# A change to a kernel

A Trainium2 kernel in Tile. Each change is traced through the code before it is run; then its result is given, and at the end why.

## The inputs

From the reference program:

~~~python
D_MODEL = 2048
BATCH = 1
SEQ = 256
DEPTH = 1
D_MIX = 2 * D_MODEL
D_ATTN = D_MODEL // 1
D_SSM = D_MIX - D_ATTN
N_HEADS = 16
HEAD_DIM = D_ATTN // N_HEADS
N_KV_HEADS = 4
Q_PER_KV = N_HEADS // N_KV_HEADS
KV_DIM = N_KV_HEADS * HEAD_DIM
CMP_LEN = 32
CMP_STRIDE = 16
CMP_HIDDEN = 256
SEL_BLOCK = 64
N_SEL = 16
WINDOW = 512
Q_BLOCK = 128
SSM_HEAD_DIM = 64
SSM_HEADS = D_SSM // SSM_HEAD_DIM
SSM_GROUPS = 4
SSM_STATE = 128
SSM_CONV = 4
SSM_CHUNK = 256
D_CONV_CH = D_SSM + 2 * SSM_GROUPS * SSM_STATE
D_FF = 5632
FFN_CONV = 3
IN_SIZES = (D_SSM, D_CONV_CH, SSM_HEADS, D_ATTN, KV_DIM, KV_DIM, KV_DIM, KV_DIM, KV_DIM, KV_DIM, 3 * N_HEADS)
D_IN = D_SSM + D_CONV_CH + SSM_HEADS + D_ATTN + 6 * KV_DIM + 3 * N_HEADS
NORM_EPS = 1e-6
NEG_INF = -1e30
FORCE_SCORE = 1e4
kernel_name = 'hymba_ssd_nsa_convffn_block'
_drawn_inputs = setup_inputs
def setup_inputs(seed: int = 0) -> dict:
    key = jax.random.key(seed)
    ks = jax.random.split(key, 24)
    nrm = lambda k, shape, s: jax.random.normal(k, shape, jnp.float32) * s
    gain = lambda k, shape: 1.0 + 0.02 * jax.random.normal(k, shape, jnp.float32)
    dt0 = jnp.exp(jax.random.uniform(ks[5], (DEPTH, SSM_HEADS), jnp.float32, np.log(1e-3), np.log(1e-1)))
    return {
        'x': nrm(ks[0], (BATCH, SEQ, D_MODEL), 1.0),
        'mix_norm_w': gain(ks[1], (DEPTH, D_MODEL)),
        'w_in': nrm(ks[2], (DEPTH, D_MODEL, D_IN), D_MODEL ** -0.5),
        'ssm_conv_w': nrm(ks[3], (DEPTH, SSM_CONV, D_CONV_CH), SSM_CONV ** -0.5),
        'ssm_conv_b': nrm(ks[4], (DEPTH, D_CONV_CH), 0.01),
        'ssm_dt_bias': dt0 + jnp.log(-jnp.expm1(-dt0)),
        'ssm_a_log': jnp.log(jax.random.uniform(ks[6], (DEPTH, SSM_HEADS), jnp.float32, 1.0, 16.0)),
        'ssm_d': 1.0 + 0.1 * jax.random.normal(ks[7], (DEPTH, SSM_HEADS), jnp.float32),
        'ssm_norm_w': gain(ks[8], (DEPTH, D_SSM)),
        'cmp_pos_k': nrm(ks[9], (DEPTH, CMP_LEN, HEAD_DIM), 0.1),
        'cmp_w1_k': nrm(ks[10], (DEPTH, CMP_LEN * HEAD_DIM, CMP_HIDDEN), (CMP_LEN * HEAD_DIM) ** -0.5),
        'cmp_w2_k': nrm(ks[11], (DEPTH, CMP_HIDDEN, HEAD_DIM), CMP_HIDDEN ** -0.5),
        'cmp_pos_v': nrm(ks[12], (DEPTH, CMP_LEN, HEAD_DIM), 0.1),
        'cmp_w1_v': nrm(ks[13], (DEPTH, CMP_LEN * HEAD_DIM, CMP_HIDDEN), (CMP_LEN * HEAD_DIM) ** -0.5),
        'cmp_w2_v': nrm(ks[14], (DEPTH, CMP_HIDDEN, HEAD_DIM), CMP_HIDDEN ** -0.5),
        'attn_norm_w': gain(ks[15], (DEPTH, D_ATTN)),
        'w_out': nrm(ks[16], (DEPTH, D_MIX, D_MODEL), D_MIX ** -0.5),
        'ffn_norm_w': gain(ks[17], (DEPTH, D_MODEL)),
        'w_up': nrm(ks[18], (DEPTH, D_MODEL, 2 * D_FF), D_MODEL ** -0.5),
        'ffn_conv_w': nrm(ks[19], (DEPTH, FFN_CONV, 2 * D_FF), FFN_CONV ** -0.5),
        'ffn_conv_b': nrm(ks[20], (DEPTH, 2 * D_FF), 0.01),
        'w_down': nrm(ks[21], (DEPTH, D_FF, D_MODEL), D_FF ** -0.5),
        'final_norm_w': gain(ks[22], (D_MODEL,)),
    }
def setup_inputs(seed=0):
    import zlib
    import numpy as np
    out = dict(_drawn_inputs(seed))
    spreads = {}
    factors = {'ssm_conv_b': 7.616,
     'ssm_norm_w': 5.418,
     'cmp_pos_k': 8.0,
     'attn_norm_w': 5.035,
     'ffn_norm_w': 4.984,
     'ffn_conv_b': 8.0,
     'final_norm_w': 2.827}
    for name, (base, spread) in spreads.items():
        noise = np.random.default_rng([zlib.crc32(name.encode()), seed]).standard_normal(out[name].shape)
        drawn = base * np.exp(spread * noise) if base else spread * noise
        out[name] = __import__('jax').numpy.asarray(drawn.astype(out[name].dtype))
    for name, factor in factors.items():
        out[name] = (out[name] * factor).astype(out[name].dtype)
    return out
~~~

## The kernel

This version passes the check below. Parts that the changes do not touch are left out, as marked.

~~~python
import math
from collections import deque
from contextlib import ExitStack
import concourse.bass as bass
import concourse.tile as tile
from concourse import mybir
from concourse.masks import make_identity
from concourse._compat import with_exitstack
F32 = mybir.dt.float32
F32R = mybir.dt.float32r
AF = mybir.ActivationFunctionType
ALU = mybir.AluOpType
AX = mybir.AxisListType
P = 128
D = 2048
L = 256
NT = 2
DFF = 5632
NK = D // P
NH = 16
NG = 4
NCMP = 15
NHID = 256
NSH = 32
EPS = 1e-6
AHEAD, LOADS, FIRST_LOADS, WARM = 3, 7, 3, 22
RAWS, SPLITS, LATE = 4, 4, 4
R_SSM = 1.5
RATE = {"b": 2, "c": 2, "dt": 2, "x": 2, "ck": 1, "cv": 1, "q": 1.45, "z": 1.45}
PLAN = "b0 b1 c0 c1 x0 dt x1 x2 x3 x4 x5 x6 x7 kc0 kc1 vc0 vc1 ks0+ks1|ck vs kw0+kw1|cv vw " \
       "q0 q1 q2 q3 z0 z1 q4 q5 z2 z3 q6 q7 z4 z5 z6 z7"
NEG = -1e30
SCALE = 128 ** -0.5
C_Z, C_XS, C_B, C_C, C_DT, C_Q = 0, 2048, 4096, 4608, 5120, 5152
C_KC, C_VC, C_KS, C_VS, C_KW, C_VW, C_GL = 7200, 7712, 8224, 8736, 9248, 9760, 10272
# ... lines 36 to 42 left out
):
    nc = tc.nc
    x, out = x[0], out[0]
    w_in, w_out, w_up, w_down = w_in[0], w_out[0], w_up[0], w_down[0]
    const = ctx.enter_context(tc.tile_pool(name="const", bufs=1))
    gp = ctx.enter_context(tc.tile_pool(name="gp", bufs=1))
    stage = ctx.enter_context(tc.tile_pool(name="stage", bufs=3))
    tmp = ctx.enter_context(tc.tile_pool(name="tmp", bufs=2))
    mmp = ctx.enter_context(tc.tile_pool(name="mmp", bufs=4, space=bass.MemoryType.PSUM))
    auxp = ctx.enter_context(tc.tile_pool(name="auxp", bufs=4, space=bass.MemoryType.PSUM))
    dram = ctx.enter_context(tc.tile_pool(name="dram", bufs=1, space=bass.MemoryType.DRAM))
    def big(slot, shape, dtype, name):
        return gp.tile(shape, dtype, tag=f"G{slot}", name=name)
    def wide(slot, shape, dtype, name):
        return gp.tile(shape, dtype, tag=f"H{slot}", name=name)
    def mm_bank():
        return mmp.tile([P, 512], F32, tag="mm", name="mm")
    def aux_bank():
        return auxp.tile([P, 512], F32, tag="aux", name="aux")
    def t256(tag, bufs=2):
        return tmp.tile([P, L], F32, tag=tag, name=tag, bufs=bufs)
    class Pinned:
        def __init__(self, eng):
            self.eng = eng
        def __getattr__(self, name):
            fn = getattr(self.eng, name)
            if not pin:
                return fn
            return lambda *a, **kw: tc.keep_in_program_order(fn(*a, **kw))
    pin = []
    V, A, T = Pinned(nc.vector), Pinned(nc.scalar), nc.tensor
    def split(hi, lo, src):
        A.activation(hi, src, AF.Copy)
        V.tensor_tensor(lo, src, hi.bitcast(F32), op=ALU.subtract)
    def split_scaled(hi, lo, src, col):
        A.activation(hi, src, AF.Copy, scale=col)
        V.scalar_tensor_tensor(lo, src, col, hi.bitcast(F32), op0=ALU.mult, op1=ALU.subtract)
    xin = []
    for t in range(NT):
        for hf in range(2):
# ... lines 83 to 87 left out
    ident = const.tile([P, P], F32, name="ident")
    make_identity(nc, ident)
    sqrt_set = const.tile([P, 1], F32, name="sqrt_set")
    V.memset(sqrt_set, 1.0)
    eps_t = const.tile([P, 1], F32, name="eps_t")
    V.memset(eps_t, EPS)
    tri = const.tile([P, P], F32, name="tri")
    nc.gpsimd.memset(tri, 1.0)
    nc.gpsimd.affine_select(tri, tri, pattern=[[1, P]], compare_op=ALU.is_ge, fill=0.0, base=0, channel_multiplier=-1)
    t31 = const.tile([P, 1], F32, name="t31")
# ... lines 98 to 100 left out
    for t in range(NT):
        ns = t + 1
        d_ = const.tile([P, 16 + 256 * ns], F32, name=f"dm{t}")
# ... lines 104 to 111 left out
    ones = const.tile([P, 1], F32, name="ones")
    nc.gpsimd.memset(ones, 1.0)
    def load_sqrt(src):
        A.activation(sqrt_set, src, AF.Sqrt)
    load_sqrt(sqrt_set)
    def rsqrt_parts(ssq, n, name, more=None):
        v = const.tile([P, n], F32, name=f"{name}_v")
        r = const.tile([P, n], F32, name=f"{name}_r")
        q = const.tile([P, n], F32, name=f"{name}_q")
        A.activation(r, ssq, AF.Sqrt, bias=eps_t if more is None else more, scale=1.0 / D)
        V.tensor_scalar(v, ssq, 1.0 / D, EPS if more is None else more, op0=ALU.mult, op1=ALU.add)
        V.reciprocal(r, r)
        if n == 1:
            V.scalar_tensor_tensor(q, r, v, r, op0=ALU.mult, op1=ALU.mult)
        else:
            V.tensor_tensor(q, r, r, op=ALU.mult)
            V.tensor_tensor(q, q, v, op=ALU.mult)
        V.tensor_scalar(q, q, -0.5, 1.5, op0=ALU.mult, op1=ALU.add)
        return r, q
    def rsqrt_mean(ssq, n, name):
        r, q = rsqrt_parts(ssq, n, name)
        V.tensor_tensor(r, r, q, op=ALU.mult)
        return r
    hc = [wide(i, [P, 4, 2, L], F32R, f"hcat{i}") for i in range(4)]
    hcat = lambda k: hc[k // 4][:, k % 4]
    mixc = const.tile([P, NK], F32, name="mixc")
    def norm_x():
        ps = aux_bank()
# ... lines 140 to 144 left out
        parts = []
        for t in range(NT):
            part = const.tile([P, 3], F32, name=f"xsq{t}")
# ... lines 148 to 155 left out
        for t in range(NT):
            tot = const.tile([P, 1], F32, name=f"xss{t}")
# ... lines 158 to 162 left out
    def split_x(ks):
        for k in ks:
            ps = aux_bank()
            c = (k % 8) * P
            for t in range(NT):
                T.transpose(ps[:, t * P:(t + 1) * P], xin[2 * t + k // 8][:, c:c + P], ident)
            split_scaled(hcat(k)[:, 0], hcat(k)[:, 1], ps[:, 0:256], mixc[:, k:k + 1])
    prm = const.tile([P, 584], F32, name="prm")
    O_CW, O_CB, O_SN, O_AN, O_FN, O_PK, O_PV, O_FW, O_FB = 0, 96, 120, 136, 152, 168, 200, 232, 496
    pcol = lambda i: prm[:, i:i + 1]
    dtb = const.tile([NSH, 1], F32, name="dtb")
    nA = const.tile([NSH, 1], F32, name="nA")
    drow = const.tile([P, NSH], F32, name="drow")
    dcol = const.tile([P, NK], F32, name="dcol")
# ... lines 177 to 179 left out
        def prow(srcs):
            pt = big(24 + len(prow_specs), [P, P], F32, f"prow{len(prow_specs)}")
            r = 0
            for s_ in srcs:
                nc.sync.dma_start(pt[r:r + s_.shape[0], :], s_)
                r += s_.shape[0]
            prow_specs.append((pt, r))
# ... lines 187 to 208 left out
    steps = []
    aux = deque()
    def tick(n):
        while n > 0 and aux:
            try:
                next(aux[0])
                n -= 1
            except StopIteration:
                aux.popleft()
    def drain():
        while aux:
            tick(1)
    def exhaust(gen):
        for _ in gen:
            pass
    def capture(fn, *a, **kw):
        k = len(steps)
        fn(*a, **kw)
        sub = steps[k:]
        del steps[k:]
        return sub
    def interleave(a, b):
        for s_, t_ in zip(a, b):
            steps.extend((s_, t_))
    class Step:
        pass
    def add_chunk(pieces, nk, ncol, mm, post=None, ticks=2, pre=None):
        kh = nk // 2
        for hf in range(2):
            s = Step()
            def load(hf=hf, s=s):
                raw = stage.tile([P, 1024], F32, tag="raw", name="raw", bufs=RAWS)
                s.raw = raw[:, :kh * ncol].rearrange("p (k c) -> p k c", k=kh)
                for dst, src in pieces(s.raw, hf * kh, kh):
                    nc.sync.dma_start(dst, src)
            def prep_hi(s=s):
                hi = stage.tile([P, 1024], F32R, tag="hi", name="whi", bufs=SPLITS)
                hv = hi[:, :kh * ncol].rearrange("p (k c) -> p k c", k=kh)
                A.activation(hv, s.raw, AF.Copy)
                s.w = [hv]
            def prep_lo(s=s):
                lo = stage.tile([P, 1024], F32R, tag="lo", name="wlo", bufs=SPLITS)
                lv = lo[:, :kh * ncol].rearrange("p (k c) -> p k c", k=kh)
                V.tensor_tensor(lv, s.raw, s.w[0].bitcast(F32), op=ALU.subtract)
                s.w.append(lv)
# ... lines 254 to 260 left out
            steps.append(s)
    def chan_pair(src, k_of, evac, nk=NK, ticks=2, pre=None):
        st = {}
        for kk in range(0, nk, 8):
            def mm(hf, w, kk=kk):
                hv, lv = w
                if kk == 0 and hf == 0:
                    st["ps"] = [mm_bank(), mm_bank()]
                ks = [(kl, kk + hf * 4 + kl) for kl in range(4)]
                for kl, k in ks:
                    for c in range(2):
                        T.matmul(st["ps"][c], hv[:, kl, c * P:(c + 1) * P], k_of(k), start=(k == 0), stop=False)
                for c in range(2):
                    for kl, k in ks:
                        T.matmul(st["ps"][c][:, 256:512], lv[:, kl, c * P:(c + 1) * P], k_of(k)[:, 0, :],
                                 start=False, stop=(k == nk - 1))
            def post():
                for c in range(2):
                    evac(c, st["ps"][c])
            add_chunk(lambda rv, k0, n, kk=kk: [(rv, src[(kk + k0) * P:(kk + k0 + n) * P, :].rearrange("(k p) c -> p k c", p=P))],
                      8, 256, mm, post if kk + 8 == nk else None, ticks, pre if kk == 0 else None)
    def join(ps, scale=None, out_=None):
        rt = t256("rt")
        u = t256("u") if out_ is None else out_
        if scale is None:
            A.activation(rt, ps[:, 256:512], AF.Copy)
            V.tensor_tensor(u, ps[:, 0:256], rt, op=ALU.add)
        else:
            A.activation(rt, ps[:, 256:512], AF.Copy, scale=scale)
            V.scalar_tensor_tensor(u, ps[:, 0:256], scale, rt, op0=ALU.mult, op1=ALU.add)
        return u
    def tok_group(src, nk, act, evac, ticks=2):
        st = {}
        for kk in range(0, nk, 4):
            def mm(hf, w, kk=kk, ts=range(NT)):
                hv, lv = w
                if kk == 0 and hf == 0:
                    st["ps"] = [mm_bank() for _ in range(NT)]
                ks = [(kl, kk + hf * 2 + kl) for kl in range(2)]
                for t in ts:
                    for kl, k in ks:
                        for hl in range(2):
                            T.matmul(st["ps"][t], act(k)[:, hl, t * P:(t + 1) * P], hv[:, kl],
                                     start=(k == 0 and hl == 0), stop=False)
                for t in ts:
                    for kl, k in ks:
                        T.matmul(st["ps"][t], act(k)[:, 0, t * P:(t + 1) * P], lv[:, kl],
                                 start=False, stop=(k == nk - 1))
            def post():
                for t in range(NT):
                    evac(t, st["ps"][t])
            add_chunk(lambda rv, k0, n, kk=kk: [(rv, src[(kk + k0) * P:(kk + k0 + n) * P, :].rearrange("(k p) c -> p k c", p=P))],
                      4, 512, mm, post if kk + 4 >= nk else None, ticks)
        return st
    tokp = const.tile([P, NT, 112], F32, name="tokp")
# ... lines 316 to 318 left out
    acum_d = dram.tile([NSH, L], F32, name="acum_d")
    def dt_softplus(t80):
        dw = big(31, [NSH, 4, L], F32, "dtw")
        xb, m, z2, p_ = (dw[:, i] for i in range(4))
# ... lines 323 to 326 left out
        V.tensor_scalar(m, xb, 0.0, None, op0=ALU.max)
        A.activation(e, xb, AF.Abs)
        yield
        A.activation(e, e, AF.Exp, scale=-1.0)
        A.activation(nA, nA, AF.Exp)
        V.tensor_scalar(nA, nA, -1.0, None, op0=ALU.mult)
        V.tensor_scalar(z2, e, 2.0, None, op0=ALU.add)
        V.reciprocal(z2, z2)
        V.tensor_tensor(e, e, z2, op=ALU.mult)
        V.tensor_tensor(z2, e, e, op=ALU.mult)
# ... lines 337 to 344 left out
        V.scalar_tensor_tensor(p_, p_, 1.0, e, op0=ALU.add, op1=ALU.mult)
        V.scalar_tensor_tensor(m, p_, 2.0, m, op0=ALU.mult, op1=ALU.add)
        V.tensor_scalar(xb, m, nA, None, op0=ALU.mult)
        V.tensor_tensor_scan(e, ones_r, xb, 0.0, op0=ALU.mult, op1=ALU.add)
        A.dma_start(acum_d, e)
        yield
        ps = aux_bank()
# ... lines 352 to 360 left out
        V.tensor_scalar(gates, gates, 1.0, None, op0=ALU.add)
# ... lines 362 to 364 left out
    dst = {}
    def dt_mm(hf, w):
        hv, lv = w
        if hf == 0:
            dst["ps"] = mm_bank()
        for kl in range(8):
            k = hf * 8 + kl
            T.matmul(dst["ps"][0:80], hv[:, kl], hcat(k), start=(k == 0), stop=False)
            T.matmul(dst["ps"][0:80, 256:512], lv[:, kl], hcat(k)[:, 0], start=False, stop=(k == NK - 1))
    def dt_post():
        ps = dst["ps"]
        rt, u = t256("rt"), big(33, [P, L], F32, "t80")
        A.activation(rt[0:80], ps[0:80, 256:512], AF.Copy)
        V.tensor_tensor(u[0:80], ps[0:80, 0:256], rt[0:80], op=ALU.add)
        aux.append(dt_softplus(u))
    def dt_job():
        add_chunk(lambda rv, k0, n: [(rv[:, :, 0:32], w_in[k0 * P:(k0 + n) * P, C_DT:C_DT + 32].rearrange("(k p) c -> p k c", p=P)),
                              (rv[:, :, 32:80], w_in[k0 * P:(k0 + n) * P, C_GL:C_GL + 48].rearrange("(k p) c -> p k c", p=P))],
                  16, 80, dt_mm, dt_post)
    def conv_ssm(ps, i):
        u = join(ps)
        acc = t256("acc")
        A.activation(acc, u, AF.Identity, bias=pcol(O_CB + i), scale=pcol(O_CW + 72 + i))
        for j in range(1, 4):
            V.scalar_tensor_tensor(acc[:, j:], u[:, :L - j], pcol(O_CW + (3 - j) * 24 + i), acc[:, j:],
                                   op0=ALU.mult, op1=ALU.add)
        return acc
# ... lines 392 to 396 left out
        for st in range(2):
# ... lines 398 to 408 left out
    def bc_evac(which, g0):
        def evac(c, ps):
            g = g0 + c
            acc = conv_ssm(ps, 16 + which * 4 + g)
            A.activation(acc, acc, AF.Silu)
            split(bc[g][:, which, 0], bc[g][:, which, 1], acc)
            if which == 1:
                aux.append(cb_group(g))
        return evac
    xs = []
    xdt = []
    def make_xdt(i):
        xd = big(16 + i, [P, NT, 512], F32, f"xdt{i}")
        xdt.append(xd)
        for t in range(NT):
            ps = aux_bank()
            for j in range(4):
                T.transpose(ps[:, j * P:(j + 1) * P], xs[i][:, j, t * P:(t + 1) * P], ident)
            V.tensor_tensor(xd[:, t].rearrange("p (h e) -> p h e", e=64), ps.rearrange("p (h e) -> p h e", e=64),
                            dt_tok(t)[:, 8 * i:8 * i + 8].unsqueeze(2).to_broadcast([P, 8, 64]), op=ALU.mult)
            yield
# ... lines 430 to 467 left out
    blk_gen, kv_done, cmp_done = [], [], []
    def xs_evac(pr):
        def evac(c, ps):
            i = pr * 2 + c
            acc = conv_ssm(ps, i)
            if i % 4 == 0:
                xs.append(big(8 + i // 4, [P, 4, L], F32, f"xs{i // 4}"))
            A.activation(xs[i // 4][:, i % 4], acc, AF.Silu)
            if i % 4 == 3:
                ssm_gens.append(make_xdt(i // 4))
                aux.append(ssm_gens[-1])
            if i == 15:
                ssm_gens.append(ssm_heads())
                aux.append(ssm_gens[-1])
# ... lines 482 to 486 left out
    def kc_evac(which, g0):
        def evac(c, ps):
            g = g0 + c
            if g == 0:
                kcv[which] = big(31 + which, [P, NG, L], F32, f"kcv{which}")
            join(ps, out_=kcv[which][:, g])
            if g == 3:
                kv_done.append(which)
                if which == 0 or 0 in cmp_done:
                    queue_blocks(which)
        return evac
    blk = [None] * 4
    def queue_blocks(which):
        blk_gen.append(blocks(which))
        aux.appendleft(blk_gen[which])
    def blocks(which):
        pos = O_PK if which == 0 else O_PV
        kv = kcv[which].rearrange("p g (m b) -> p b g m", b=16)
        for qd in range(4):
            bt = big(12 + qd, [P, 8, 2, 60], F32R, f"blk{which}{qd}")
            blk[qd] = bt
            bf = tmp.tile([P, 512], F32, tag="w512", name="blkf", bufs=1)[:, 0:480].rearrange("p (b r) -> p b r", b=8)
# ... lines 509 to 514 left out
    def kx_evac(b, g0):
        def evac(c, ps):
            g = g0 + c
            if kcat[g] is None:
                kt = big(20 + g, [P, 2, 528], F32R, f"kcat{g}")
                V.memset(kt[:, :, 15:16].bitcast(F32), 0.0)
                kcat[g] = kt
            u = join(ps).rearrange("p (s k) -> p s k", s=2)
            dv_ = [kcat[g][:, hl, 16:528].rearrange("p (s b k) -> p s b k", s=2, b=2)[:, :, b] for hl in range(2)]
            split(dv_[0], dv_[1], u)
        return evac
    def cmp_job(which, w1, ticks):
        st = {}
        w1v = w1[0].rearrange("(o d) c -> d o c", d=P)
        for qd in range(4):
            def mm(hf, w, qd=qd):
                hv, lv = w
                if qd == 0 and hf == 0:
                    st["ps"] = aux_bank()
                for i in range(4):
                    pos = qd * 8 + hf * 4 + i
                    b_ = blk[qd][:, hf * 4 + i]
                    if pos == 0:
                        T.matmul(st["ps"][0:120, 0:256], b_, hv[:, i], start=True, stop=False)
                    T.matmul(st["ps"][0:60, 0:256], b_[:, 0], lv[:, i], start=False, stop=False)
                    if pos > 0:
                        T.matmul(st["ps"][0:120, 0:256], b_, hv[:, i], start=False, stop=(pos == 31))
            def post():
                aux.appendleft(cmp_tail(which, st["ps"]))
                cmp_done.append(which)
                if which == 0 and 1 in kv_done:
                    queue_blocks(1)
            add_chunk(lambda rv, k0, n, qd=qd: [(rv, w1v[:, qd * 8 + k0:qd * 8 + k0 + n, :])], 8, 256, mm,
                      post if qd == 3 else None, ticks, (lambda: exhaust(blk_gen[which])) if qd == 0 else None)
    def thrice(v):
        return v.unsqueeze(2).to_broadcast([P, v.shape[1], 3, NCMP])
    def places(v):
        return v.rearrange("p a (i k) -> p a i k", i=3)[:, :, :, 0:NCMP]
    def cmp_tail(which, ps1):
        w2 = tmp.tile([P, 2, P], F32, tag="w2", name="w2", bufs=1)
# ... lines 555 to 558 left out
        ps = aux_bank()
# ... lines 560 to 562 left out
        rt = t256("rt")[:, 0:120].rearrange("p (j r) -> p j r", j=2)
# ... lines 564 to 577 left out
        ps = aux_bank()
# ... lines 579 to 597 left out
    def v_evac(b):
        def evac(t, ps):
            if b == 0 and t == 0:
                for g_ in ssm_gens:
                    exhaust(g_)
            vt = big(16 + 2 * b + t, [P, 2, 512], F32R, f"v{b}{t}")
            split(vt[:, 0], vt[:, 1], ps)
            vv[b, t] = vt
        return evac
# ... lines 607 to 610 left out
    def attention(g):
# ... lines 612 to 614 left out
        nm = [tmp.tile([P, 4, 3], F32, tag=f"nm{t}", name=f"nm{t}", bufs=1) for t in range(NT)]
        sm = [tmp.tile([P, 4, 3], F32, tag=f"sm{t}", name=f"sm{t}", bufs=1) for t in range(NT)]
        slope = [2.0 ** (-0.5 * (4 * g + h + 1)) for h in range(4)]
        def scores(t, h):
            qh = q[h // 2][:, h % 2, :, t * P:(t + 1) * P]
            dstp = p0[:, h] if t == 0 else p1[h // 2][:, h % 2]
            for lo_, n in ((0, 272), (272, 256))[:t + 1]:
                ps = aux_bank()
                kh, kl = kcat[g][:, 0, lo_:lo_ + n], kcat[g][:, 1, lo_:lo_ + n]
                T.matmul(ps[:, :n], qh[:, 0], kh, start=True, stop=False)
                T.matmul(ps[:, :n], qh[:, 0], kl, start=False, stop=False)
                T.matmul(ps[:, :n], qh[:, 1], kh, start=False, stop=True)
                V.scalar_tensor_tensor(dstp[:, lo_:lo_ + n], dm[t][:, lo_:lo_ + n], slope[h], ps[:, :n],
                                       op0=ALU.mult, op1=ALU.add)
        def stats(t, pt, hs):
            n = len(hs)
            o_ = nm[t][:, hs[0]:hs[0] + n]
            V.tensor_reduce(o_[:, :, 0], pt[:, :, 0:16], axis=AX.X, op=ALU.max, negate=True)
            if t == 0:
                V.tensor_reduce(o_[:, :, 1:3], pt[:, :, 16:272].rearrange("p h (b k) -> p h b k", b=2),
                                axis=AX.X, op=ALU.max, negate=True)
            else:
                for i in range(n):
                    V.tensor_reduce(o_[:, i, 1:3], pt[:, i, 16:528].rearrange("p (s b k) -> p b s k", s=2, b=2),
                                    axis=AX.XY, op=ALU.max, negate=True)
        def exps(t, h):
            pt = p0[:, h] if t == 0 else p1[h // 2][:, h % 2]
            for b in range(3):
                if b == 0:
                    v_ = pt[:, 0:16]
                elif t == 0:
                    v_ = pt[:, 16 + (b - 1) * P:16 + b * P]
                else:
                    v_ = pt[:, 16:528].rearrange("p (s b k) -> p s b k", s=2, b=2)[:, :, b - 1]
                A.activation(v_, v_, AF.Exp, bias=nm[t][:, h, b:b + 1], accum_out=sm[t][:, h, b:b + 1])
# ... lines 650 to 665 left out
        def place_cmp(t):
            pc[t] = tmp.tile([P, 512], F32, tag="w512", name="pc", bufs=1)[:, 0:384].rearrange("p (h k) -> p h k", h=4)
            V.memset(pc[t], 0.0)
            for h0, src in ((0, p0),) if t == 0 else ((0, p1[0]), (2, p1[1])):
                n = src.shape[1]
                V.tensor_tensor(places(pc[t][:, h0:h0 + n]), thrice(src[:, :, 0:NCMP]),
                                sm[t][:, h0:h0 + n, 0:1].unsqueeze(3).to_broadcast([P, n, 3, NCMP]), op=ALU.mult)
        def trans(t, blk_):
            lo_ = 16 + (blk_ - 1) * P
            ps = aux_bank()
            for h in range(4):
                pt = p0[:, h] if t == 0 else p1[h // 2][:, h % 2]
# ... lines 678 to 683 left out
            if blk_ == 0:
                A.activation(r[0:96, 0], ps[0:96], AF.Copy)
                V.tensor_tensor(r[32:64, 0], ps[32:64], r[32:64, 0].bitcast(F32), op=ALU.subtract)
            else:
                split(r[:, 0], r[:, 1], ps)
            return r
        def pv(po, t, blk_, r, first, last):
            gs = slice(g * P, (g + 1) * P)
            if blk_ == 0:
                T.matmul(po, vcmp[0][0:96, gs], r[0:96, 0], start=first, stop=last)
                return
            vt = vv[(blk_ - 1) % 2, (blk_ - 1) // 2]
            vh, vl = vt[:, 0, gs], vt[:, 1, gs]
            T.matmul(po, vh, r[:, 0], start=first, stop=False)
            T.matmul(po, vl, r[:, 0], start=False, stop=False)
            T.matmul(po, vh, r[:, 1], start=False, stop=last)
        def finish(po, t):
            pov = po.rearrange("p (h q) -> p h q", h=4)
            A.activation(yat[g][:, :, t * P:(t + 1) * P], pov, AF.Copy)
            sq = tmp.tile([P, 512], F32, tag="w512", name="asqt", bufs=1)
            A.activation(sq, po, AF.Square)
            acc = asq[0][:, t * P:(t + 1) * P]
            sv = sq.rearrange("p (h q) -> p q h", h=4)
            if g == 0:
                V.tensor_reduce(acc, sv, axis=AX.X, op=ALU.add)
            else:
                rd = t256("acc")[:, 0:P]
                V.tensor_reduce(rd, sv, axis=AX.X, op=ALU.add)
                V.tensor_tensor(acc, acc, rd, op=ALU.add)
        for h in range(4):
            scores(0, h)
            yield
        stats(0, p0, range(4))
        for h in range(4):
            scores(1, h)
            exps(0, h)
            if h == 3:
                scored.add(g)
            yield
        norm(0, p0, range(4))
# ... lines 724 to 740 left out
        yield
        po = aux_bank()
        a0 = trans(0, 0)
        norm(1, p1[1], [2, 3])
        pv(po, 0, 1, a1, True, False)
        yield
        pv(po, 0, 2, a2, False, False)
        prev = trans(1, 1)
        yield
        pv(po, 0, 0, a0, False, True)
        finish(po, 0)
        place_cmp(1)
        po = aux_bank()
        for b in (2, 3, 4, 0):
            nxt = trans(1, b)
            pv(po, 1, b - 1 if b else 4, prev, b == 2, False)
            prev = nxt
            yield
        pv(po, 1, 0, prev, False, True)
        finish(po, 1)
        yield
    def q_evac(pr):
        def evac(c, ps):
            if c == 0:
                if pr >= 3:
                    while (pr - 3) // 2 not in scored:
                        tick(1)
                qp[pr] = big(24 + pr % 3, [P, 2, 2, L], F32R, "qp")
            u = join(ps, scale=SCALE)
            split(qp[pr][:, c, 0], qp[pr][:, c, 1], u)
            if pr % 2 == 1 and c == 1:
                aux.append(attention(pr // 2))
        return evac
    ssq = [None]
    def z_evac(pr):
        def evac(c, ps):
            i = pr * 2 + c
            u = join(ps)
            s_ = t256("acc")
            A.activation(s_, u, AF.Silu)
            y = xs[i // 4][:, i % 4]
            V.tensor_tensor(y, y, s_, op=ALU.mult)
            if i == 0:
                ssq[0] = t256("bc1", 1)
                A.activation(ssq[0], y, AF.Square)
            else:
                A.activation(s_, y, AF.Square)
                V.tensor_tensor(ssq[0], ssq[0], s_, op=ALU.add)
        return evac
    pair_of = {
        "b": (C_B, lambda pr: bc_evac(0, 2 * pr)), "c": (C_C, lambda pr: bc_evac(1, 2 * pr)), "x": (C_XS, xs_evac),
        "kc": (C_KC, lambda pr: kc_evac(0, 2 * pr)), "vc": (C_VC, lambda pr: kc_evac(1, 2 * pr)),
        "ks": (C_KS, lambda pr: kx_evac(0, 2 * pr)), "kw": (C_KW, lambda pr: kx_evac(1, 2 * pr)),
        "q": (C_Q, q_evac), "z": (C_Z, z_evac),
    }
    def job(word):
# ... lines 797 to 799 left out
        elif word in ("vs", "vw"):
            b = 0 if word == "vs" else 1
            c0 = (C_VS, C_VW)[b]
            tok_group(w_in[:, c0:c0 + 512], NK, hcat, v_evac(b), ticks=rate)
        elif word in ("ck", "cv"):
            cmp_job(0 if word == "ck" else 1, cmp_w1_k if word == "ck" else cmp_w1_v, rate)
        else:
            c0, evac = pair_of[word[:-1]]
            pr = int(word[-1])
            chan_pair(w_in[:, c0 + pr * 256:c0 + (pr + 1) * 256], hcat, evac(pr), ticks=rate)
    for group in PLAN.split():
        sides = [[capture(job, w) for w in side.split("+")] for side in group.split("|")]
        sides = [[s_ for sub in side for s_ in sub] for side in sides]
        n_ = max(len(side) for side in sides)
        order = sorted((((k + 0.5) * n_ / len(side), si, k) for si, side in enumerate(sides) for k in range(len(side))))
        steps.extend(sides[si][k] for _, si, k in order)
    ys = [None] * 16
    ycat = lambda k: ys[k // 2][:, k % 2]
    rr = {}
    def token_rsqrt(sq, name):
        ps = aux_bank()
        for t in range(NT):
            T.matmul(ps[:, t:t + 1], sq(t), ones[:, 0:1], start=True, stop=True)
        return rsqrt_mean(ps[:, 0:2], 2, name)
    def split_attn():
        rr["a"] = token_rsqrt(lambda t: asq[0][:, t * P:(t + 1) * P], "ra")
        yield
        for k in range(16):
            if k % 2 == 0:
                ys[k // 2] = big(16 + k // 2, [P, 2, 2, L], F32R, f"ya{k}")
            split_scaled(ycat(k)[:, 0], ycat(k)[:, 1], yat[k // 4][:, k % 4], pcol(O_AN + k))
            if k % 2 == 1:
                yield
    def split_ssm():
        for k in range(16):
            if k % 2 == 0:
                ys[8 + k // 2] = big(24 + k // 2, [P, 2, 2, L], F32R, f"ys{k}")
            split_scaled(ycat(16 + k)[:, 0], ycat(16 + k)[:, 1], xs[k // 4][:, k % 4], pcol(O_SN + k))
            if k % 2 == 1:
                yield
        rr["s"] = token_rsqrt(lambda t: ssq[0][:, t * P:(t + 1) * P], "rs")
        yield
    x1 = [None] * 4
    xsq = const.tile([P, NT, 4], F32, name="xsqs")
    hc2 = [None] * 4
    hcat2 = lambda k: hc2[k // 4][:, k % 4]
    def transpose_x1(c):
        for kk in range(4):
            k = 4 * c + kk
            if kk == 0:
                hc2[c] = wide(c, [P, 4, 2, L], F32R, f"hcatf{c}")
            ps = aux_bank()
            for t in range(NT):
                T.transpose(ps[:, t * P:(t + 1) * P], x1[c][:, t, kk * P:(kk + 1) * P], ident)
            split_scaled(hcat2(k)[:, 0], hcat2(k)[:, 1], ps[:, 0:256], pcol(O_FN + k))
            yield
    def wout_evac(c, part):
        def evac(t, ps):
            sl = x1[c][:, t]
            V.scalar_tensor_tensor(sl, ps, rr[part][:, t:t + 1], sl, op0=ALU.mult, op1=ALU.add)
            if part == "s":
                jk = tmp.tile([P, 512], F32, tag="w512", name="junk", bufs=1)
                A.activation(jk, sl, AF.Square, accum_out=xsq[:, t, c:c + 1])
                if t == 1:
                    aux.append(transpose_x1(c))
                    if c == 3:
                        drain()
                        aux.append(make_r2())
        return evac
    r2bc = [None]
    def make_r2():
        tot = const.tile([P, NT], F32, name="x1ss")
        V.tensor_reduce(tot, xsq, axis=AX.X, op=ALU.add)
        r2 = rsqrt_mean(tot, NT, "r2")
        yield
        ps = aux_bank()
        for t in range(NT):
            T.matmul(ps[:, t * P:(t + 1) * P], r2[:, t:t + 1].to_broadcast([P, P]), ident, start=True, stop=True)
        r2bc[0] = t256("bc1", 1)
        V.tensor_copy(r2bc[0], ps[:, 0:256])
        yield
    n_before = len(steps)
    for c in range(4):
        for part, r0_ in (("a", 0), ("s", D)):
            tok_group(w_out[r0_:r0_ + D, c * 512:(c + 1) * 512], NK,
                      (lambda k: ycat(k)) if part == "a" else (lambda k: ycat(16 + k)), wout_evac(c, part))
    def start_wout():
        drain()
        aux.append(split_attn())
        drain()
        aux.append(split_ssm())
    steps[n_before].pre = start_wout
    def load_x(c):
        def f():
            x1[c] = big(12 + c, [P, NT, 512], F32, f"x1_{c}")
            for t in range(NT):
                nc.sync.dma_start(x1[c][:, t], x[t * P:(t + 1) * P, c * 512:(c + 1) * 512])
        return f
    for c in range(4):
        steps[n_before + 16 * c + 1].pre = load_x(c)
    steps[n_before + 7].drain_after = True
    acts = [None] * 22
    act_slots = [8, 9, 10, 11] + list(range(16, 34))
    acat = lambda k: acts[k // 2][:, k % 2]
    gl_ = {}
    def conv_ffn(ps, i, out_):
        u = join(ps)
        V.tensor_tensor(u, u, r2bc[0], op=ALU.mult)
        A.activation(out_, u, AF.Identity, bias=pcol(O_FB + i), scale=pcol(O_FW + 176 + i))
        for j in range(1, 3):
            V.scalar_tensor_tensor(out_[:, j:], u[:, :L - j], pcol(O_FW + (2 - j) * 88 + i), out_[:, j:],
                                   op0=ALU.mult, op1=ALU.add)
    def gate_evac(pr):
        def evac(c, ps):
            if c == 0:
                drain()
            g_ = t256("gate", 2)
            conv_ffn(ps, pr * 2 + c, g_)
            A.activation(g_, g_, AF.Silu)
            gl_[c] = g_
        return evac
    def val_evac(pr):
        def evac(c, ps):
            k = pr * 2 + c
            acc = t256("acc")
            conv_ffn(ps, 44 + k, acc)
            V.tensor_tensor(acc, acc, gl_[c], op=ALU.mult)
            if c == 0:
                acts[pr] = big(act_slots[pr], [P, 2, 2, L], F32R, f"act{pr}")
            split(acat(k)[:, 0], acat(k)[:, 1], acc)
        return evac
    for pr in range(22):
        chan_pair(w_up[:, pr * 256:(pr + 1) * 256], hcat2, gate_evac(pr))
        chan_pair(w_up[:, DFF + pr * 256:DFF + (pr + 1) * 256], hcat2, val_evac(pr))
    fsq = const.tile([P, NT, 4], F32, name="fsq")
    fnw = []
    xw = []
    def load_fnw():
        ft = wide(0, [P, 4, 512], F32, "fnw")
        nc.sync.dma_start(ft.rearrange("p c e -> p (c e)"), final_norm_w.partition_broadcast(P))
        fnw.append(ft)
        for hf in range(2):
            xw.append(wide(1 + hf, [P, 2, NT, 512], F32, f"xw{hf}"))
    def down_evac(c):
        def evac(t, ps):
            sl = x1[c][:, t]
            V.tensor_tensor(sl, ps, sl, op=ALU.add)
            jk = tmp.tile([P, 512], F32, tag="w512", name="junk", bufs=1)
            A.activation(jk, sl, AF.Square, accum_out=fsq[:, t, c:c + 1])
            V.tensor_tensor(xw[c // 2][:, c % 2, t], sl, fnw[0][:, c], op=ALU.mult)
        return evac
    fpart = const.tile([P, NT], F32, name="fpart")
    def partial_sums():
        V.tensor_reduce(fpart, fsq[:, :, 0:3], axis=AX.X, op=ALU.add)
        V.tensor_scalar(fpart, fpart, 1.0 / D, EPS, op0=ALU.mult, op1=ALU.add)
    def finish_tokens(t):
        rf, qf = rsqrt_parts(fsq[:, t, 3:4], 1, f"rf{t}", more=fpart[:, t:t + 1])
        for hf in range(2):
            o_ = xw[hf][:, :, t]
            for c in range(2):
                V.tensor_scalar(o_[:, c], o_[:, c], rf, qf, op0=ALU.mult, op1=ALU.mult)
            nc.sync.dma_start(out[t * P:(t + 1) * P, hf * 1024:(hf + 1) * 1024].rearrange("p (c e) -> p c e", c=2), o_)
    n_down = len(steps)
    for c in range(4):
        dst_ = tok_group(w_down[:, c * 512:(c + 1) * 512], 44, acat, down_evac(c))
    steps[n_down + 2].pre = load_fnw
    steps[n_down + 40].pre = lambda: load_sqrt(fsq[:, 0, 0:1])
    steps[-12].pre = partial_sums
    last = steps[-LATE:]
    for s_ in last[:-1]:
        s_.mm = lambda s_=s_: s_.mm_t(0)
    def last_mm():
        last[-1].mm_t(0)
        down_evac(3)(0, dst_["ps"][0])
        finish_tokens(0)
        for s_ in last:
            s_.mm_t(1)
        down_evac(3)(1, dst_["ps"][1])
        finish_tokens(1)
    last[-1].mm = last_mm
    last[-1].post = None
    n = len(steps)
    li = pi = 0
    def loads_to(i):
        nonlocal li
        while li < n and li <= i:
            if steps[li].load:
                steps[li].load()
            li += 1
    loads_to(FIRST_LOADS)
    load_params()
    norm_x()
    pin.append(1)
    steps[0].prep[0]()
    split_x(range(0, 4))
    steps[0].prep[1]()
    steps[1].prep[0]()
    split_x(range(4, 8))
    steps[1].prep[1]()
    pi = 2
    credit = 0.0
    for i in range(n):
        loads_to(i + LOADS)
        while pi < n and pi <= i + (AHEAD if i > 1 else 2):
            for f_ in steps[pi].prep:
                f_()
            pi += 1
        s = steps[i]
        if s.pre:
            s.pre()
        s.mm()
        if i < 2:
            split_x(range(8 + 4 * i, 12 + 4 * i))
        elif i == 3:
            pin.clear()
            make_params()
        if s.post:
            s.post()
        credit = min(credit + s.ticks, 4.0)
        tick(int(credit))
        credit -= int(credit)
        if getattr(s, "drain_after", False):
            drain()
_INS = ['x', 'mix_norm_w', 'w_in', 'ssm_conv_w', 'ssm_conv_b', 'ssm_dt_bias', 'ssm_a_log', 'ssm_d', 'ssm_norm_w',
        'cmp_pos_k', 'cmp_w1_k', 'cmp_w2_k', 'cmp_pos_v', 'cmp_w1_v', 'cmp_w2_v', 'attn_norm_w', 'w_out',
        'ffn_norm_w', 'w_up', 'ffn_conv_w', 'ffn_conv_b', 'w_down', 'final_norm_w']
_OUTS = [((1, 256, 2048), 'float32')]
def kernel(**inputs):
    import numpy as _np
    import concourse.bacc as _bacc
    import concourse.tile as _tile
    from concourse import mybir as _mybir
    from concourse.bass_utils import run_bass_kernel_spmd as _run
    nc = _bacc.Bacc("TRN2", target_bir_lowering=False, num_devices=1)
    arrays, args = {}, []
    for name in _INS:
        a = _np.ascontiguousarray(inputs[name])
        arrays[f"in_{name}_dram"] = a
        args.append(nc.dram_tensor(f"in_{name}_dram", a.shape, _mybir.dt.from_np(a.dtype), kind="ExternalInput").ap())
    for i, (shape, dtype) in enumerate(_OUTS):
        dt = _mybir.dt.from_np(_np.dtype(dtype))
        args.append(nc.dram_tensor(f"out_{i}_dram", shape, dt, kind="ExternalOutput").ap())
    with _tile.TileContext(nc) as tc:
        hymba_kernel(tc, *args)
    r = _run(nc, [arrays], core_ids=[0])
    got = tuple(r.results[0][f"out_{i}_dram"] for i in range(len(_OUTS)))
    return got[0]
~~~

## The check

Each version is built for the chip and then run in the instruction-level simulator with its race detector on. The run must end, and the outputs must be finite and agree with the reference within bounds. A version can fail by a data race, a semaphore race, a deadlock, NaN or inf, wrong values, a read of memory that it has not written, or a refusal by the build. The simulator fills memory that was never written with NaN and refuses most reads of bytes that still belong to an earlier tile. Tile gives a tile its slot at its first write; tiles of one tag take their slots in the order in which the code first writes them, while other ready work may be reordered; a deadlock over slots is found when the kernel is built. The race detector takes semaphore waits and drains, with what follows from them, as order. Queue order serves between TensorE's matmuls and transposes, except in the row-tile case below; on another engine it does not order a compute instruction's write after an earlier compute instruction's read, whatever the distance. It also counts as data races, when nothing orders them, two engines on one PSUM bank and 32-partition quadrant, reads included; two matmuls from different row tiles of one tiling mode into one bank and quadrant; and two Pool instructions in which different Q7 cores both read or both write the same 16 partitions, the cores being counted from each operand's start partition. A wait on an engine's compute instruction covers its earlier compute instructions. Most reads of SBUF or PSUM bytes last written under another tensor's name are refused, padding included.

## Change 1, to the kernel above

~~~diff
--- before.py
+++ after.py
@@ -933,51 +933,229 @@
         chan_pair(w_up[:, DFF + pr * 256:DFF + (pr + 1) * 256], hcat2, val_evac(pr))
     fsq = const.tile([P, NT, 4], F32, name="fsq")
     fnw = []
-    xw = []
+    tqs = []
     def load_fnw():
         ft = wide(0, [P, 4, 512], F32, "fnw")
         nc.sync.dma_start(ft.rearrange("p c e -> p (c e)"), final_norm_w.partition_broadcast(P))
         fnw.append(ft)
-        for hf in range(2):
-            xw.append(wide(1 + hf, [P, 2, NT, 512], F32, f"xw{hf}"))
+    def prod_steps(src, np_, pr, act, banks, first, last):
+        for kl in range(2):
+            k = 2 * pr + kl
+            def mm(hf, w, k=k, kl=kl, ids=((0, 0), (0, 1), (1, 0), (1, 1))):
+                hv, lv = w
+                x_ = banks["x"]
+                if not x_:
+                    x_.extend(banks["xb"]() for _ in range(4))
+                for t, n in ids:
+                    for hl in range(2):
+                        T.matmul(x_[2 * t + n], act(k)[:, hl, t * P:(t + 1) * P], hv[:, n],
+                                 start=(first and kl == 0 and hl == 0), stop=False)
+                for t, n in ids:
+                    T.matmul(x_[2 * t + n], act(k)[:, 0, t * P:(t + 1) * P], lv[:, n],
+                             start=False, stop=(last and kl == 1))
+            s = Step()
+            def load(k=k, s=s):
+                raw = stage.tile([P, 1024], F32, tag="raw", name="raw", bufs=RAWS)
+                s.raw = raw.rearrange("p (n c) -> p n c", n=2)
+                nc.sync.dma_start(raw, src[k * P:(k + 1) * P, np_ * 1024:(np_ + 1) * 1024])
+            s.load = load
+            s.prep = halves(s, lambda s=s: s.raw)
+            s.mm = lambda s=s, mm=mm: mm(0, s.w)
+            s.mm_ids = lambda ids, s=s, mm=mm: mm(0, s.w, ids=ids)
+            s.post = s.pre = None
+            s.ticks = 2
+            steps.append(s)
+    def halves(s, src, n=2):
+        def prep_hi():
+            hi = stage.tile([P, 1024], F32R, tag="hi", name="whi", bufs=SPLITS)
+            hv = hi.rearrange("p (n c) -> p n c", n=2)
+            A.activation(hv[:, 0:n], src()[:, 0:n], AF.Copy)
+            s.w = [hv]
+        def prep_lo():
+            lo = stage.tile([P, 1024], F32R, tag="lo", name="wlo", bufs=SPLITS)
+            lv = lo.rearrange("p (n c) -> p n c", n=2)
+            V.tensor_tensor(lv[:, 0:n], src()[:, 0:n], s.w[0].bitcast(F32)[:, 0:n], op=ALU.subtract)
+            s.w.append(lv)
+        return prep_hi, prep_lo
+    def seven_steps(src, np_, pr, parts, banks, first, last):
+        st = {}
+        def product(bank, a_, w, n, x_first=False):
+            (hv, lv), (ah, al) = w, a_()
+            kw = dict(start=False, stop=False)
+            T.matmul(bank, ah, hv[:, n], start=x_first, stop=False)
+            T.matmul(bank, al, hv[:, n], **kw)
+            T.matmul(bank, ah, lv[:, n], start=False, stop=last and any(bank is b for b in banks["y"]))
+        def y(i):
+            if not banks["y"]:
+                banks["y"].extend(banks["yb"]() for _ in range(4))
+            return banks["y"][i]
+        def mm_a(s):
+            product(y(0), lambda: parts["a11"], s.w, 0, first)
+            product(y(1), lambda: parts["s1"], s.w, 1, first)
+        def mm_b(s):
+            product(banks["x"][0], lambda: parts["a12"], s.w, 0)
+            product(banks["x"][1], lambda: parts["s4"], s.w, 1)
+        def mm_c(s):
+            product(y(2), lambda: parts["s2"], s.w, 0, first)
+            product(y(3), lambda: parts["s3"], s.w, 1, first)
+        def mm_d(s):
+            product(banks["x"][2], lambda: parts["a22"], s.w, 0)
+        def load_row(kl):
+            def load():
+                raw = stage.tile([P, 1024], F32, tag="raw", name="raw", bufs=RAWS)
+                st[kl] = raw.rearrange("p (n c) -> p n c", n=2)
+                k = 2 * pr + kl
+                nc.sync.dma_start(raw, src[k * P:(k + 1) * P, np_ * 1024:(np_ + 1) * 1024])
+            return load
+        def t1():
+            V.tensor_tensor(st[0][:, 1], st[0][:, 1], st[0][:, 0], op=ALU.subtract)
+        def t23():
+            q_ = tqs[0][:, 0]
+            st["q"] = q_
+            V.tensor_tensor(q_[:, 0], st[1][:, 1], st[0][:, 1], op=ALU.subtract)
+            V.tensor_tensor(q_[:, 1], q_[:, 0], st[0][:, 0], op=ALU.subtract)
+        def t4():
+            q_ = tqs[0][:, 1]
+            st["r"] = q_
+            V.tensor_tensor(q_[:, 0], st[1][:, 0], st["q"][:, 0], op=ALU.subtract)
+        def ready():
+            while "a22" not in parts:
+                tick(1)
+        for mm, load, pre, key, n in ((mm_a, load_row(0), t1, 0, 2), (mm_b, load_row(1), None, 1, 2),
+                                      (mm_c, None, t23, "q", 2), (mm_d, None, t4, "r", 1)):
+            s = Step()
+            s.load = load
+            hl = halves(s, lambda key=key: st[key], n)
+            s.prep = ((pre,) if pre else ()) + hl
+            s.mm = lambda s=s, mm=mm: mm(s)
+            s.post = None
+            s.pre = ready if key == 0 else None
+            s.ticks = 0
+            steps.append(s)
+    def sums(pr, places_, parts):
+        at = acts[pr]
+        a_ = tmp.tile([P, 512], F32, tag="w512", name="arow", bufs=1).rearrange("p (k t) -> p k t", k=2)
+        V.tensor_tensor(a_, at[:, :, 0].bitcast(F32), at[:, :, 1].bitcast(F32), op=ALU.add)
+        a11, a21, a12, a22 = a_[:, 0, 0:P], a_[:, 0, P:], a_[:, 1, 0:P], a_[:, 1, P:]
+        sv = tqs[0][:, 1, 1].rearrange("p (s t) -> p s t", s=4)
+        yield
+        V.tensor_tensor(sv[:, 0], a21, a22, op=ALU.add)
+        V.tensor_tensor(sv[:, 1], sv[:, 0], a11, op=ALU.subtract)
+        V.tensor_tensor(sv[:, 2], a11, a21, op=ALU.subtract)
+        V.tensor_tensor(sv[:, 3], a12, sv[:, 1], op=ALU.subtract)
+        yield
+        spots = places_() + [at[:, 0, :, P:]]
+        for i in range(4):
+            split(spots[i][:, 0], spots[i][:, 1], sv[:, i])
+            parts[f"s{i + 1}"] = spots[i][:, 0], spots[i][:, 1]
+            if i % 2:
+                yield
+        parts["a11"] = at[:, 0, 0, 0:P], at[:, 0, 1, 0:P]
+        parts["a12"] = at[:, 1, 0, 0:P], at[:, 1, 1, 0:P]
+        parts["a22"] = at[:, 1, 0, P:], at[:, 1, 1, P:]
+    SEVEN = list(range(8))
+    spare = []
+    def make_spare():
+        for i in (2, 3):
+            h_ = wide(i, [P, 8, 2, P], F32R, f"sums{i}")
+            spare.extend(h_[:, j] for j in range(8))
+        for tag in ("rt", "u", "acc", "gate"):
+            for _ in range(2):
+                spare.append(tmp.tile([P, 2, P], F32R, tag=tag, name=f"sums_{tag}", bufs=2))
+    parts = [{} for _ in SEVEN]
+    def gather():
+        make_spare()
+        for i, pr in enumerate(SEVEN):
+            yield from sums(pr, lambda i=i: spare[3 * i:3 * i + 3], parts[i])
+    def start_down():
+        drain()
+        tq = wide(1, [P, 2, 2, 512], F32, "tq")
+        tqs.append(tq)
+        aux.append(gather())
+    def merge(np_, banks):
+        y_ = banks["y"]
+        c0, c1 = x1[2 * np_], x1[2 * np_ + 1]
+        u, v = tqs[0][:, 0, 0], tqs[0][:, 0, 1]
+        add = lambda o, a, b: V.tensor_tensor(o, a, b, op=ALU.add)
+        A.activation(u, y_[2], AF.Copy)
+        add(c0[:, 0], y_[0], c0[:, 0])
+        add(u, y_[0], u)
+        yield
+        add(v, y_[1], u)
+        add(c1[:, 0], c1[:, 0], v)
+        yield
+        add(u, y_[3], u)
+        add(c0[:, 1], c0[:, 1], u)
+        yield
+        add(u, y_[1], u)
+        add(c1[:, 1], c1[:, 1], u)
+        yield
     def down_evac(c):
         def evac(t, ps):
             sl = x1[c][:, t]
             V.tensor_tensor(sl, ps, sl, op=ALU.add)
             jk = tmp.tile([P, 512], F32, tag="w512", name="junk", bufs=1)
             A.activation(jk, sl, AF.Square, accum_out=fsq[:, t, c:c + 1])
-            V.tensor_tensor(xw[c // 2][:, c % 2, t], sl, fnw[0][:, c], op=ALU.mult)
+            V.tensor_tensor(sl, sl, fnw[0][:, c], op=ALU.mult)
         return evac
     fpart = const.tile([P, NT], F32, name="fpart")
-    def partial_sums():
-        V.tensor_reduce(fpart, fsq[:, :, 0:3], axis=AX.X, op=ALU.add)
-        V.tensor_scalar(fpart, fpart, 1.0 / D, EPS, op0=ALU.mult, op1=ALU.add)
+    def partial_sums(t):
+        V.tensor_reduce(fpart[:, t:t + 1], fsq[:, t, 0:3], axis=AX.X, op=ALU.add)
+        V.tensor_scalar(fpart[:, t:t + 1], fpart[:, t:t + 1], 1.0 / D, EPS, op0=ALU.mult, op1=ALU.add)
     def finish_tokens(t):
         rf, qf = rsqrt_parts(fsq[:, t, 3:4], 1, f"rf{t}", more=fpart[:, t:t + 1])
-        for hf in range(2):
-            o_ = xw[hf][:, :, t]
-            for c in range(2):
-                V.tensor_scalar(o_[:, c], o_[:, c], rf, qf, op0=ALU.mult, op1=ALU.mult)
-            nc.sync.dma_start(out[t * P:(t + 1) * P, hf * 1024:(hf + 1) * 1024].rearrange("p (c e) -> p c e", c=2), o_)
+        for c in range(4):
+            o_ = x1[c][:, t]
+            V.tensor_scalar(o_, o_, rf, qf, op0=ALU.mult, op1=ALU.mult)
+            (nc.scalar if c % 2 else nc.sync).dma_start(out[t * P:(t + 1) * P, c * 512:(c + 1) * 512], o_)
+    plain = [pr for pr in range(22) if pr not in SEVEN]
+    orders = ["pppp" + "sp" * 8 + "pp", "pp" + "sp" * 4 + "p" + "sp" * 4 + "ppp"]
+    down = []
     n_down = len(steps)
-    for c in range(4):
-        dst_ = tok_group(w_down[:, c * 512:(c + 1) * 512], 44, acat, down_evac(c))
+    for np_, order in enumerate(orders):
+        banks = {"x": [], "y": [], "xb": aux_bank if np_ == 0 else mm_bank, "yb": mm_bank if np_ == 0 else aux_bank}
+        down.append(banks)
+        left = {"p": list(plain), "s": list(range(len(SEVEN)))}
+        for i, o in enumerate(order):
+            j = left[o].pop(0)
+            if o == "p":
+                prod_steps(w_down, np_, j, acat, banks, i == 0, i == len(order) - 1)
+            else:
+                seven_steps(w_down, np_, SEVEN[j], parts[j], banks, j == 0, j == len(SEVEN) - 1)
+                if j == len(SEVEN) - 1:
+                    steps[-1].post = lambda np_=np_, banks=banks: aux.append(merge(np_, banks))
+        if np_ == 0:
+            def post0(banks=banks):
+                drain()
+                for t in range(NT):
+                    for n_ in range(2):
+                        down_evac(n_)(t, banks["x"][2 * t + n_])
+            steps[-1].post = post0
+    steps[n_down].pre = start_down
     steps[n_down + 2].pre = load_fnw
     steps[n_down + 40].pre = lambda: load_sqrt(fsq[:, 0, 0:1])
-    steps[-12].pre = partial_sums
     last = steps[-LATE:]
-    for s_ in last[:-1]:
-        s_.mm = lambda s_=s_: s_.mm_t(0)
+    for i, s_ in enumerate(last[:-1]):
+        s_.mm = (lambda s_=s_: s_.mm_ids(((0, 0), (0, 1)))) if i < 2 else (lambda s_=s_: s_.mm_ids(((0, 0),)))
     def last_mm():
-        last[-1].mm_t(0)
-        down_evac(3)(0, dst_["ps"][0])
+        drain()
+        x_ = down[1]["x"]
+        last[-1].mm_ids(((0, 0),))
+        down_evac(2)(0, x_[0])
+        partial_sums(0)
+        for s_ in last[-2:]:
+            s_.mm_ids(((0, 1),))
+        down_evac(3)(0, x_[1])
         finish_tokens(0)
         for s_ in last:
-            s_.mm_t(1)
-        down_evac(3)(1, dst_["ps"][1])
+            s_.mm_ids(((1, 0),))
+        down_evac(2)(1, x_[2])
+        partial_sums(1)
+        for s_ in last:
+            s_.mm_ids(((1, 1),))
+        down_evac(3)(1, x_[3])
         finish_tokens(1)
     last[-1].mm = last_mm
-    last[-1].post = None
     n = len(steps)
     li = pi = 0
     def loads_to(i):
~~~

### Trace

1. The diff in order.
 - `xw` goes and `tqs` comes. `load_fnw` now allocates only `wide(0)`.
 - `prod_steps` and `halves` are new: tags "raw", "hi", "lo", one 128-row by 1024-column weight row per step, four x banks.
 - `seven_steps` is new: four steps per pair, with y banks and x banks.
 - `sums`, `make_spare`, `gather`, `start_down` and `merge` are new: H1, H2, H3, tags "rt", "u", "acc", "gate", "w512", and the `x1` slices.
 - `down_evac` scales `x1` in place. `partial_sums(t)` and `finish_tokens(t)` work per token block and store four pieces on two queues.
 - The down loop, `post0`, the `pre` hooks and `last_mm` are rebuilt.
 - `steps[n_down + 40].pre` remains as unchanged context.

2. Step counts. `prod_steps` appends 2 steps and `seven_steps` appends 4. The first order, `"pppp" + "sp" * 8 + "pp"`, gives 8 + 8·6 + 4 = 60 steps. The second gives 4 + 24 + 2 + 24 + 6 = 60. Each order has 14 p and 8 s, so `left` is used up exactly. `SEVEN` is 0..7 and `plain` is 8..21.

3. Algebra. Row 2pr is [B11, B12] and row 2pr+1 is [B21, B22]. `t1` leaves T1 = B12−B11 in `st[0][:, 1]`. `t23` gives T2 = B22−T1, then T2−B11 = B22−B12 = T3. `t4` gives B21−T2, the negative of T4. In `sums`, s1 = a21+a22, s2 = s1−a11, s3 = a11−a21, s4 = a12−s2. The y banks hold P1 = a11·B11, P5 = s1·T1, P6 = s2·T2 and P7 = s3·T3. x0 takes a12·B21, x1 takes s4·B22, and x2 takes a22·(−T4).

4. `merge`: u = y2, c0 block 0 gains y0, and u = y0+y2. Then v = y1+u goes into c1 block 0, u+y3 goes into c0 block 1, and u+y1 goes into c1 block 1. These are C11, C12, C21 and C22 by Winograd's form, with matching signs. Each vector add has at most one PSUM input.

5. Is `tqs[0]` there before `t23` uses it? The first s step is n_down+8 and its c step is n_down+10, prepared at i = n_down+7. `start_down` runs as the `pre` of n_down, so the tile exists. `sv` is `tqs[0][:, 1, 1]`, while `t4` writes `tqs[0][:, 1, 0]` and `halves` with n=1 reads only index 0. Disjoint.

6. Spots: `make_spare` gives 16 from H2 and H3 plus 8 from four tags, 24 in all, and `spare[3 * i:3 * i + 3]` ends at 24. The fourth spot is `at[:, 0, :, P:]`, the old a21, which no seven-product reads. It is written after `a_` was formed. Sizes: `[P, 8, 2, P]` is 8192 bytes, as are `tq` and the old `hcatf`; `[P, 2, P]` is 1024 bytes, as is `t256`. Nothing in the down phase asks for those four tags again. `ready` ticks until "a22" exists, so step a never sees a missing key.

7. PSUM. In pass 0, x takes four aux banks and y takes four mm banks. In pass 1 they swap. `start` is set on the first p step's first matmul of each x bank, and at j == 0 on each y bank. All groups have a bank each, so no `first_mm` clears another group's bits, which the Trainium skill's PSUM page says spans the whole 2 KiB bank. Does pass 1 ask for mm banks before `merge` has read them? `post0` begins with `drain()`, so the merge is traced before the first pass-1 matmul. Slots can be released in order.

8. Raw slots: four, while loads run seven steps ahead. `st[0]` lives from step a's load to `t23`, and `st[1]` to `t4`. The c and d steps load nothing, so the next raw tiles wait only for preps that depend on earlier tiles. There is no cycle. hi/lo have four slots; the last four steps keep exactly four weight pairs.

9. End: `last` is four p steps. Blocks (0,0) and (0,1) run for the first two, (0,0) for the third, and the rest in `last_mm`. Each id is covered once on each of the four: (0,1) is finished by `last[-2:]`, and (1,0) and (1,1) by loops over all four. `stop` falls on `last[3]` each time. `drain()` puts `merge` before the `x1` additions. `partial_sums(t)` reads columns 0..2 after `down_evac(2)(t, …)`. Fine.

10. The retained hook: `steps[n_down + 40].pre = lambda: load_sqrt(fsq[:, 0, 0:1])`. Does it displace a `ready`? The s group for m = 5 starts at 8 + 30 = 38, so 40 is its c step, whose `pre` is None. Nothing is displaced. But who writes `fsq[:, 0, 0:1]`? The only writer is `accum_out=fsq[:, t, c:c + 1]` in `down_evac`. Before, `tok_group` with nk = 44 made 22 steps per c, so `down_evac(0)` ran after step n_down+21, ahead of 40. Now `down_evac(0)(0, …)` is called from `post0`, attached to the last step of the first pass, n_down+59. At n_down+40 no write of `fsq` has been traced.

11. Could another line fill it? `fsq = const.tile([P, NT, 4], F32, name="fsq")` has no memset beside it, and the omitted blocks lie before this allocation. `load_sqrt` is `A.activation(sqrt_set, src, AF.Sqrt)`, a real ScalarE read of 4 bytes on each of 128 partitions. Reordering cannot rescue it: the read comes first in the code, so a later write would be ordered behind it, never before it. A tile gets its slot at its first write, and this tile has had none, so the read either meets bytes never written or has no slot at all. `sqrt_set` feeds no output, so the output would not show it as a value; the read itself is what fails.

12. Weighing: products, banks, slots and the ending hold. The read in step 10 occurs on every schedule, at pass 0's 41st step, before any down evacuation. The forecast is a refused read of never-written `fsq`. A refusal while building, because the tile has no slot, is the nearest alternative.

Verdict before the run: it reads memory that it has not written, or goes out of bounds (chance of passing: 4 in 100).

### Result

The version read memory that it had not written, or went out of bounds.

~~~text
RuntimeError: Attempt to read data for sbuf tensor fsq_138 (id: 35) accessed memory that's uninitialized
~~~

## Trying a fix

Steps 10 and 11 of the trace found it: the message's `fsq_138` is the tile `fsq`, read by `load_sqrt` at `n_down + 40`, before `post0` at `n_down + 59` first writes it. The hook, while it reads `fsq`, must follow `post0`; `n_down + 62`, a step whose `pre` is free, keeps both the dependency and the early Sqrt.

~~~diff
--- before.py
+++ after.py
@@ -1134,5 +1134,5 @@
     steps[n_down].pre = start_down
     steps[n_down + 2].pre = load_fnw
-    steps[n_down + 40].pre = lambda: load_sqrt(fsq[:, 0, 0:1])
+    steps[n_down + 62].pre = lambda: load_sqrt(fsq[:, 0, 0:1])
     last = steps[-LATE:]
     for i, s_ in enumerate(last[:-1]):
~~~

The first pass ends at `n_down + 59`, where `post0` writes columns 0 and 1 of `fsq` for both token blocks. Step `n_down + 62` is the third of the second pass's four opening p steps, so its `pre` is None and the first `ready`, at `n_down + 64`, survives. The patch adds no tile. The remaining risk is a fault hidden behind the early read, in the slots of `spare`, the bank swap or the numerics; recounting those finds none. Chance of passing: 88 in 100.

The patched version passed the check.

The run confirms that the early read was the only fault the check raised; the patched version was not run on a chip. The patch cures it: the dummy Sqrt now comes after `post0` has written its operand, and all of the change stays. What it gives up is that the Sqrt stands 22 steps later. `n_down + 60`, whose `pre` is also None, would serve as well. The hook need not follow `post0` at all if it reads something else: `load_sqrt(sqrt_set)` at `n_down + 40`, with an operand that `V.memset(sqrt_set, 1.0)` has written, would also remove the unwritten read. Neither alternative was run.

## Why change 1 failed

The check's text gives the rule: a version fails by a read of memory that it has not written. It makes no exception for a value that is never used.

Before the change, `tok_group` with nk = 44 made 11 chunks of two steps, so channel group 0 was evacuated after n_down+21, and the hook at 40 came later.

On a chip (not run), the printed lines use `sqrt_set` only as this dummy activation's operand, so stale bytes would not reach the output: only the checker objects.

The trace in hindsight. The forecast was right. Step 10 decided it, by placing the hook against the new and the old writer. Step 11 added that neither a memset nor reordering could fill the column. Both hold. Step 12 kept open a build refusal for want of a slot; the message settles that the read was reached and refused as uninitialized. The patched version settles the doubts over the seven-product algebra, the spots, the bank swap and the ending for the simulator only. No deciding step had to guess at what a left-out line does to `fsq`, since those lines come before its allocation.

To carry over. When a loop is re-blocked so that its evacuations come later, recheck every hook placed at a fixed step number, such as `steps[n_down + 40].pre`: find the first write of what it reads, and whether the new index displaces another hook.
